# One transformer layer with parallel mixers, differential attention and squared-ReLU feed-forward

A Trainium2 kernel in Tile, and a series of changes to it. Each change is traced through the code, then its result is given.

The kernel splits fp32 operands into a high and a low F32R part and forms most products with three matmuls (`mm3`) into PSUM. Convolution, gating, Fourier and attention work is interleaved through `tick`, which runs queued side work, and through `fill`, which pops pieces of the output projection from `fillers` during `attention`. The feed-forward part computes 32 blocks with `up`, squares the ReLU, and adds pairs of blocks to the residual tiles `x2` with `down`. SBUF and PSUM tiles share slots by tag, mostly one slot per tag, with three for `stg`, eight for each `small` tag, two for `big`, three for `sm` and one for `av`. TensorE work is kept in program order by `mm` and `tr`; the other engines are mostly ordered by data dependencies and by the release of slots.

## The inputs

The reference program's inputs, by name, type and shape:

~~~text
x: float32 [1, 1024, 1024]
norm1_g: float32 [1, 1024]
w_in: float32 [1, 1024, 2048]
lam_q1: float32 [1, 32]
lam_k1: float32 [1, 32]
lam_q2: float32 [1, 32]
lam_k2: float32 [1, 32]
subln_g: float32 [1, 64]
conv_dw_w: float32 [1, 31, 256]
conv_dw_b: float32 [1, 256]
conv_ln_g: float32 [1, 256]
conv_ln_b: float32 [1, 256]
conv_pw_w: float32 [1, 256, 256]
conv_pw_b: float32 [1, 256]
fnet_w: float32 [1, 4, 64, 64]
fnet_b: float32 [1, 256]
sgu_ln_g: float32 [1, 256]
sgu_ln_b: float32 [1, 256]
sgu_w: float32 [1, 4, 128, 128]
sgu_b: float32 [1, 4, 128]
w_out: float32 [1, 1024, 1024]
norm2_g: float32 [1, 1024]
w_up: float32 [1, 1024, 4096]
w_down: float32 [1, 4096, 1024]
final_g: float32 [1024]
~~~

## The kernel

This version passes the check below. Parts that the changes do not touch are left out, as marked.

~~~python
import math
from contextlib import ExitStack
import numpy as np
import concourse.bass as bass
import concourse.tile as tile
from concourse import mybir
from concourse.masks import make_identity
F32 = mybir.dt.float32
F32R = mybir.dt.float32r
BF16 = mybir.dt.bfloat16
AF = mybir.ActivationFunctionType
ALU = mybir.AluOpType
AX = mybir.AxisListType
PSUM = bass.MemoryType.PSUM
DRAM = bass.MemoryType.DRAM
P = 128
S = 1024
D = 1024
NB = 8
HEADS = 4
TAPS = 31
PAD = 15
DFF = 4096
EPS = 1e-6
SCALE = 32 ** -0.5
LAM_INIT = 0.8 - 0.6 * math.exp(-0.3 * 0)
HALF = math.sqrt(0.5)
NVEC = 77
SL = 44
F15 = 3
G = 1
class Trunk:
    def __init__(self, ctx, tc, io):
        self.tc, self.nc, self.io = tc, tc.nc, io
        self.sb = ctx.enter_context(tc.tile_pool(name="sb", bufs=1))
        self.ps = ctx.enter_context(tc.tile_pool(name="ps", bufs=1, space=PSUM))
        self.dr = ctx.enter_context(tc.tile_pool(name="dr", bufs=1, space=DRAM))
        self.n = 0
        self.turn = 0
        self.wturn = 0
        self.pinned = False
        self.ticks = 0
        self.side = {}
        self.fillers = []
    def t(self, tag, shape, dt=F32, bufs=1):
        self.n += 1
        return self.sb.tile(shape, dt, tag=tag, name=f"{tag}_{self.n}", bufs=bufs)
    def big(self):
        self.n += 1
        return self.ps.tile([P, 1024], F32, tag="big", name=f"big_{self.n}", bufs=2)
    def sm(self, tag="sm"):
        self.n += 1
        return self.ps.tile([P, 512], F32, tag=tag, name=f"{tag}_{self.n}", bufs=3 if tag == "sm" else 1)
    def bank(self, tags):
        self.turn += 1
        return self.sm(tags[self.turn % len(tags)])
    def small(self, w, bufs=8):
        return self.t(f"c{w}", [P, w], F32, bufs=bufs)
    def at(self, tick, *fns):
        self.side.setdefault(tick, []).extend(fns)
    def tick(self):
        for f in self.side.pop(self.ticks, []):
            f()
        self.ticks += 1
    def fill(self, n=1):
        for _ in range(n):
            if self.fillers:
                self.fillers.pop(0)()
    def mm(self, *a, **k):
        self.tc.keep_in_program_order(self.nc.tensor.matmul(*a, **k))
    def tr(self, out, in_):
        self.tc.keep_in_program_order(self.nc.tensor.transpose(out, in_, self.ident))
    def split(self, src, hi, lo, eng=None):
        self.pin(self.nc.scalar.copy(hi, src))
        self.pin((eng or self.nc.vector).tensor_tensor(lo, src, hi.bitcast(F32), op=ALU.subtract))
    def pin(self, inst):
        if self.pinned:
            self.tc.keep_in_program_order(inst)
    def mm3(self, out, lh, ll, rh, rl, start, stop):
        self.mm(out, lh, rh, start=start, stop=False)
        self.mm(out, lh, rl, start=False, stop=False)
        self.mm(out, ll, rh, start=False, stop=stop)
    def power(self, out, in_, w):
        self.pin(self.nc.gpsimd.tensor_tensor(out, in_, self.mhalf[:, :w], op=ALU.pow))
    def rstd_of(self, ss, n, w=1):
        v = self.small(w)
        self.pin(self.nc.vector.tensor_scalar(v, ss, 1.0 / n, EPS, op0=ALU.mult, op1=ALU.add))
        r = self.small(w)
        self.power(r, v, w)
        return r
    def biased(self, src, b, hi, lo):
        self.nc.scalar.activation(hi, src, AF.Identity, bias=b)
        self.nc.vector.scalar_tensor_tensor(lo, src, b, hi.bitcast(F32), op0=ALU.add, op1=ALU.subtract)
    def wslots(self):
        self.wturn ^= 1
        return [f"W{4 * self.wturn + x}" for x in range(4)]
    def weights(self, dram, j):
        slots = self.wslots()
        w, todo = [], []
        for h in range(2):
            hi = self.t(slots[h], [P, 4, 256], F32R)
            lo = self.t(slots[2 + h], [P, 4, 256], F32R)
            st = self.t("stg", [P, 4, 256], F32, bufs=3)
            self.pin(self.nc.sync.dma_start(st, dram[j, :, 4 * h:4 * h + 4, :]))
            todo.append(lambda eng=self.nc.gpsimd, st=st, hi=hi, lo=lo: self.split(st, hi, lo, eng))
            w += [(hi[:, k, :], lo[:, k, :]) for k in range(4)]
        return w, todo
    def constants(self):
        nc, io = self.nc, self.io
# ... lines 110 to 113 left out
        self.vec = self.t("vec", [P, NVEC])
        nc.sync.dma_start(self.vec, io["vec"])
        self.identb = self.t("identb", [P, P], BF16)
        nc.vector.tensor_copy(self.identb, self.ident)
# ... lines 118 to 120 left out
        self.diag = self.t("diag", [P, HEADS, P], BF16)
        nc.gpsimd.dma_start(self.diag, io["diag"])
        v = self.vec
        self.dw_w = [v[:, 0:31], v[:, 31:62]]
# ... lines 125 to 131 left out
        self.qst = self.dr.tile([8, 112, S], F32, name="qst", tag="qst")
        self.kst = self.dr.tile([8, 112, S], F32, name="kst", tag="kst")
        self.vst = self.dr.tile([HEADS, P, NB, P], F32, name="vst", tag="vst")
    def bias_rows(self):
        keep = self.tc.keep_in_program_order
        for m in range(8):
            keep(self.nc.sync.dma_start(self.qst[m, 96:112, :], self.io["qbias"][m // 2]))
            keep(self.nc.sync.dma_start(self.kst[m, 96:112, :], self.io["kbias"]))
    def lam(self):
        nc, io = self.nc, self.io
        lv = self.t("lamv", [P, 4, 32])
        keep = self.tc.keep_in_program_order
        keep(nc.sync.dma_start(lv, io["lamv"].partition_broadcast(P)))
        keep(nc.vector.tensor_tensor(lv[:, 0:2, :], lv[:, 0:2, :], lv[:, 2:4, :], op=ALU.mult))
        d = self.small(2)
        nc.vector.tensor_reduce(d, lv[:, 0:2, :], axis=AX.X, op=ALU.add)
        e = self.small(2)
        nc.scalar.activation(e, d, AF.Exp)
        self.neglam = self.t("neglam", [P, 1])
        nc.vector.tensor_scalar(self.neglam, e[:, 1:2], -LAM_INIT, None, op0=ALU.add)
        nc.vector.tensor_tensor(self.neglam, self.neglam, e[:, 0:1], op=ALU.subtract)
    def norm(self, xt, xn, gain):
        nc = self.nc
        ss = self.small(1)
        self.pin(nc.scalar.activation(xn, xt, AF.Square, accum_out=ss))
        r = self.rstd_of(ss, D)
        self.pin(nc.vector.scalar_tensor_tensor(xn, xt, r, gain, op0=ALU.mult, op1=ALU.mult))
    def transposed(self, tags):
        return [[self.t(tags[2 * q + x], [P, 2, 512], F32R) for x in range(2)] for q in range(4)]
    def xb(self, x, k, tb):
        return self.xt[tb // 4][k // 2][x][:, k % 2, tb % 4 * P:tb % 4 * P + P]
    def transpose_in(self, xn, tb, qs, banks):
        pvs = [pt.rearrange("p (k t) -> p k t", k=2) for pt in banks]
        for q, pv in zip(qs, pvs):
            for i, x in enumerate(xn):
                for k in range(2):
                    c = 2 * q + k
                    self.tr(pv[:, k, i * P:(i + 1) * P], x[:, c * P:(c + 1) * P])
        ts = slice(tb % 4 * P, tb % 4 * P + 2 * P)
        for q, pv in zip(qs, pvs):
            hi, lo = self.xt[tb // 4][q]
            self.split(pv, hi[:, :, ts], lo[:, :, ts])
    def columns(self):
        w = self.ahead
        if self.groups:
            self.ahead, todo = self.weights(self.io["w_in"], self.groups.pop(0))
            for f in todo:
                f()
        return w
    def cols_transposed(self, w, j):
        out = self.big()
        cs = slice(j * P, j * P + P)
        for h in range(2):
            ts = slice(512 * h, 512 * h + 512)
            for k in range(8):
                hi, lo = self.xt[h][k // 2]
                self.mm3(out[:, ts], w[k][0][:, cs], w[k][1][:, cs], hi[:, k % 2, :], lo[:, k % 2, :], k == 0, k == 7)
                if k % 4 == 3:
                    self.tick()
        return out
    def cols_tokens(self, w, tb):
        out = self.sm()[:, 0:256]
        for k in range(8):
            self.mm3(out, self.xb(0, k, tb), self.xb(1, k, tb), w[k][0], w[k][1], k == 0, k == 7)
        return out
# ... lines 197 to 230 left out
    def mixer_d_u(self, w, tbs):
        if self.ticks == 0:
            self.u = [self.t(f"T{17 + h}", [P, 4, 256]) for h in range(2)]
        for tb in tbs:
            pt = self.cols_tokens(w, tb)
            self.pin(self.nc.scalar.copy(self.u[tb // 4][:, tb % 4, :], pt))
            self.tick()
# ... lines 238 to 266 left out
    def mixer_d_load(self):
        nc, io = self.nc, self.io
        self.sguw = self.t("T15", [P, 2, 4, P], F32R)
        st = self.t("stg", [P, 4, P], F32, bufs=3)
        nc.sync.dma_start(st, io["sgu_wT"])
        self.split(st, self.sguw[:, 0], self.sguw[:, 1])
    def mixer_d_gate(self, g):
        nc = self.nc
        pt = self.bank(("av", "sm"))
        ps = pt.rearrange("p (n c) -> p n c", n=8)
        gs = slice(64 * g, 64 * g + 64)
        for h in range(2):
            self.mm3(ps[:, 4 * h:4 * h + 4, :], self.sguw[:, 0, g, :], self.sguw[:, 1, g, :],
                     self.vh[h][:, :, gs], self.vl[h][:, :, gs], True, True)
        for h in range(2):
            ug = self.u[h][:, :, gs]
            nc.vector.scalar_tensor_tensor(ug, ps[:, 4 * h:4 * h + 4, :], self.sgu_b[g], ug, op0=ALU.add, op1=ALU.mult)
    def mixer_d_out(self, c, h):
        if c == h == 0:
            tags = ["T7", "T8", "T5", "T6"]
            self.yd = [[self.t(tags[2 * i + x], [P, S], F32R) for x in range(2)] for i in range(2)]
        pt = self.bank(("av", "sm"))
        for i in range(4):
            self.tr(pt[:, i * P:(i + 1) * P], self.u[h][:, i, c * P:(c + 1) * P])
        ts = slice(512 * h, 512 * h + 512)
        self.split(pt, self.yd[c][0][:, ts], self.yd[c][1][:, ts])
# ... lines 293 to 308 left out
    def conv_tap(self, c, j):
        nc, z = self.nc, self.z[c]
        if j == 0:
            self.acc.append(self.t(f"T{3 + c}", [P, S]))
            nc.vector.tensor_scalar(self.acc[c], z[:, 0:S], self.dw_w[c][:, 0:1], self.dw_b[c], op0=ALU.mult, op1=ALU.add)
        else:
            nc.vector.scalar_tensor_tensor(self.acc[c], z[:, j:j + S], self.dw_w[c][:, j:j + 1], self.acc[c],
                                           op0=ALU.mult, op1=ALU.add)
    def mixer_b_load(self):
        nc, io = self.nc, self.io
        self.pw = self.t("T1", [P, 2, 2, 256], F32R)
        st = self.t("stg", [P, 2, 256], F32, bufs=3)
        nc.sync.dma_start(st, io["conv_pw_w"])
        self.split(st, self.pw[:, 0], self.pw[:, 1])
# ... lines 323 to 344 left out
    def mixer_b_silu(self, c, h):
        nc = self.nc
        if c == h == 0:
            self.zh = [self.t(f"T{12 + i}", [P, S], F32R) for i in range(2)]
            self.zl = [self.t(f"T{3 + i}", [P, S], F32R) for i in range(2)]
        pt = self.bank(("av", "sm"))
        for i in range(4):
            self.tr(pt[:, i * P:(i + 1) * P], self.xc[h][:, i, c * P:(c + 1) * P])
        z2 = self.sq.rearrange("p a b c -> p (a b c)")[:, 512 * (c % 2):512 * (c % 2) + 512]
        nc.scalar.activation(z2, pt, AF.Silu, bias=self.ln_b[c], scale=self.ln_g[c])
        ts = slice(512 * h, 512 * h + 512)
        self.split(z2, self.zh[c][:, ts], self.zl[c][:, ts])
    def mixer_b_out(self, c, h):
        if c == h == 0:
            tags = ["T17", "T18", "T9", "T10"]
            self.yb = [[self.t(tags[2 * i + x], [P, S], F32R) for x in range(2)] for i in range(2)]
        pt = self.sm()
        ts = slice(512 * h, 512 * h + 512)
        cs = slice(c * P, c * P + P)
        for k in range(2):
            self.mm3(pt, self.pw[:, 0, k, cs], self.pw[:, 1, k, cs], self.zh[k][:, ts], self.zl[k][:, ts], k == 0, k == 1)
        self.biased(pt, self.pw_b[c], self.yb[c][0][:, ts], self.yb[c][1][:, ts])
# ... lines 367 to 384 left out
    def v_cols(self):
        nc = self.nc
        w = self.columns()
        for tb in range(NB):
            pt = self.cols_tokens(w, tb)
            vv = self.t("avs", [P, HEADS, P], F32R, bufs=2)
            src = pt.rearrange("p (h c) -> p h c", h=HEADS)
            self.split(src, vv[:, :, 0:64], vv[:, :, 64:128])
            nc.sync.dma_start(self.vst[:, :, tb, :].rearrange("h p x -> p h x"), vv.bitcast(F32))
            self.tick()
    def mixer_c_cols(self):
        w = self.columns()
        tags = ["T9", "T10", "T11", "T12"]
        self.ct = [[self.t(tags[2 * c + x], [P, S], F32R) for x in range(2)] for c in range(2)]
        for c in range(2):
            ps = self.cols_transposed(w, c)
            self.split(ps, self.ct[c][0], self.ct[c][1])
    def mixer_c_load(self):
        nc, io = self.nc, self.io
        self.fc = self.t("T14", [P, 2, P], F32R)
        nc.gpsimd.dma_start(self.fc, io["dft_ch"])
        self.nyq = self.t("nyq", [P, 2], F32R)
        nc.gpsimd.dma_start(self.nyq, io["nyq"])
    def mixer_c_channels(self, q):
        if q == 0:
            self.x1 = [self.t(("T13", "T0")[h], [P, 4, 256]) for h in range(2)]
        pt = self.sm()
        for i in range(2):
            ts = slice((2 * q + i) * P, (2 * q + i + 1) * P)
            for c in range(2):
                self.mm3(pt[:, 256 * i + c * P:256 * i + (c + 1) * P], self.ct[c][0][:, ts], self.ct[c][1][:, ts],
                         self.fc[:, 0, :], self.fc[:, 1, :], True, True)
        self.nc.scalar.copy(self.x1[q // 2][:, 2 * (q % 2):2 * (q % 2) + 2, :], pt.rearrange("p (i c) -> p i c", i=2))
# ... lines 418 to 463 left out
    def mixer_c_positions(self, pr, which):
# ... lines 465 to 470 left out
        def stat(ref):
            i, j = ref
            return self.csh[i][:, j, cs], self.csl[i][:, j, cs]
        for r in (0, 4):
            self.mm3(pv[:, r, :], *stat(cosr[r]), tc[:, 0, r, :], tc[:, 1, r, :], True, True)
        for r in (2, 1, 3):
            rr = slice(r, 9 - r, 8 - 2 * r)
            self.mm3(pv[:, rr, :], *stat(cosr[r]), tc[:, 0, rr, :], tc[:, 1, rr, :], True, False)
            self.mm3(pv[:, rr, :], *stat(sinr[r]), ts[:, 0, rr, :], ts[:, 1, rr, :], False, True)
        hi, lo = ((self.ah, self.al), (self.bh, self.bl))[which]
        self.split(pv.rearrange("p r k -> p k r"), hi[:, pr, 0:512].rearrange("p (k r) -> p k r", r=8),
                   lo[:, pr, 0:512].rearrange("p (k r) -> p k r", r=8))
        if which == 0:
            pn = self.sm("av")[0:n, 0:2]
            lh, ll = stat(cosr[0])
            self.mm(pn, lh, self.nyq, start=True, stop=False)
            self.mm(pn, ll, self.nyq, start=False, stop=True)
            self.split(pn, hi[:, pr, 512:514], lo[:, pr, 512:514])
    def mixer_c_out(self, pr, half):
        if pr == half == 0:
            tags = ["T15", "T11", "T19", "T20"]
            self.yc = [[self.t(tags[2 * c + x], [P, S], F32R) for x in range(2)] for c in range(2)]
        fw = self.fw
        ws = slice(pr * P, pr * P + P)
        ks = slice(half, half + 512)
        pt = self.sm()
        self.mm3(pt, fw[0:66, 0, 0, ws], fw[0:66, 0, 1, ws], self.ah[:, pr, ks], self.al[:, pr, ks], True, False)
        m = fw[:, 1] if half == 0 else self.fwn
        self.mm3(pt, m[0:62, 0, ws], m[0:62, 1, ws], self.bh[:, pr, ks], self.bl[:, pr, ks], False, True)
        os = slice(0, 512) if half == 0 else slice(1023, 511, -1)
        self.biased(pt, self.fn_b[pr], self.yc[pr][0][:, os], self.yc[pr][1][:, os])
    def load_k(self, h, tags):
        self.ks[h] = []
        for m in range(2):
            kt = self.t(tags[m], [112, S], F32R, bufs=3 if tags[m] == "stg" else 1)
            self.nc.sync.dma_start(kt.bitcast(F32), self.kst[2 * h + m])
            self.ks[h].append(kt)
    def load_v(self, h):
        v = self.t(f"X{4 + h % 2}", [P, NB, P], F32R)
        self.nc.sync.dma_start(v.bitcast(F32), self.vst[h])
        self.vs[h] = v
    def load_q(self, h, half, tag):
        self.qt[h] = self.t(tag, [112, 2, 512], F32R, bufs=3 if tag == "stg" else 1)
        self.nc.sync.dma_start(self.qt[h].bitcast(F32), self.qst[2 * h:2 * h + 2, :, 512 * half:512 * half + 512].rearrange("m r t -> r m t"))
    def scores(self, n, step):
        nc = self.nc
        h, pr = 2 * (n // 8) + n % 2, n % 8 // 2
        i, m = divmod(step, 2)
        if step == 0:
            if n == 0:
                self.load_k(0, ("stg", "stg"))
                self.load_q(0, 0, "stg")
            else:
                if n == 2 or pr == 0:
                    self.load_k(h, (f"X{2 * (h % 2)}", f"X{2 * (h % 2) + 1}"))
                if n == 2 or pr % 2 == 0:
                    self.load_q(h, pr // 2, f"X{6 + h % 2}")
                if pr == 0:
                    self.load_v(h)
            self.st[n] = dict(h=h, pr=pr, sums=[None, None], rec=[None, None], w=[[None, None], [None, None]])
        st = self.st[n]
        qb = 2 * pr + i
        if m == 0:
            st["sums"][i] = self.small(2)
        sc = self.big()
        q = self.qt[h][:, m, (qb % 4) * P:(qb % 4 + 1) * P]
        for kh in range(2):
            own = qb - 4 * kh
            if not 0 <= own < 4:
                parts = [(0, 4)]
            else:
                parts = [x for x in ((0, own), (own, own + 1), (own + 1, 4)) if x[0] < x[1]]
            for x, y in parts:
                cs = slice(512 * kh + P * x, 512 * kh + P * y)
                dg = x == own and y == own + 1
                self.mm(sc[:, cs], q, self.ks[h][m][:, cs], start=True, stop=not dg)
                if dg:
                    self.mm(sc[:, cs], self.identb, self.diag[:, h, :], start=False, stop=True)
        nm = self.small(1)
        nc.vector.tensor_reduce(nm, sc, axis=AX.X, op=ALU.max, negate=True)
        if m == 0:
            tag = self.p1.pop(0)
            self.p1.append(tag)
        else:
            tag = f"W{4 + i}"
        p = self.t(tag, [P, S])
        nc.scalar.activation(p, sc, AF.Exp, bias=nm, accum_out=st["sums"][i][:, m:m + 1])
        st["w"][i][m] = p
        if m == 1:
            self.combine(n, i)
    def combine(self, n, i):
        nc = self.nc
        st = self.st[n]
        sums = st["sums"][i]
        rec = st["rec"][i] = self.small(2)
        nc.vector.reciprocal(rec, sums)
        cc = self.small(1)
        nc.vector.scalar_tensor_tensor(cc, sums[:, 0:1], self.neglam, rec[:, 1:2], op0=ALU.mult, op1=ALU.mult)
        p1, p2 = st["w"][i]
        if i == 1:
            nc.vector.scalar_tensor_tensor(p1, p2, cc, p1, op0=ALU.mult, op1=ALU.add)
        else:
            nc.gpsimd.tensor_scalar(p2, p2, cc, 0.0, op0=ALU.mult, op1=ALU.add)
            nc.gpsimd.tensor_tensor(p1, p1, p2, op=ALU.add)
    def turned(self, n, kp):
        st = self.st[n]
        pv = self.sm().rearrange("p (k q) -> p k q", k=2)
        for i in range(2):
            for kk in range(2):
                kb = 2 * kp + kk
                self.tr(pv[:, kk, i * P:(i + 1) * P], st["w"][i][0][:, kb * P:(kb + 1) * P])
        wt = self.t(("X12", "X13")[kp % 2], [P, 2, 2, 256], F32R)
        self.split(pv, wt[:, 0], wt[:, 1])
        st["wt"] = st.get("wt", []) + [wt]
    def apply(self, n, kp):
        st = self.st[n]
        if kp == 0:
            st["av"] = self.sm("av")
        av, v, wt = st["av"], self.vs[st["h"]], st["wt"][kp]
        for kk in range(2):
            kb = 2 * kp + kk
            if kb > 0:
                self.mm(av[0:64, 0:256], v[:, kb, 0:64], wt[:, 1, kk, :], start=False, stop=False)
            self.mm(av[:, 0:256], v[:, kb, :], wt[:, 0, kk, :], start=kb == 0, stop=kb == 7)
            if kb == 0:
                self.mm(av[0:64, 0:256], v[:, kb, 0:64], wt[:, 1, kk, :], start=False, stop=False)
        if kp == 3:
            st["avs"] = self.t("avs", [P, 256], F32, bufs=2)
            self.nc.scalar.copy(st["avs"], av[:, 0:256])
    def heads_out(self, n):
        nc = self.nc
        st = self.st[n]
        po = self.sm()
        for i in range(2):
            self.mm(po[:, 64 * i:64 * i + 64], st["avs"][:, i * P:(i + 1) * P], self.fold, start=True, stop=True)
        ss = self.small(2)
        oo = self.t("oo", [P, P], F32, bufs=2)
        nc.scalar.copy(oo, po[:, 0:P])
        junk = self.t("junk", [P, P], F32)
        for i in range(2):
            nc.scalar.activation(junk[:, 64 * i:64 * i + 64], oo[:, 64 * i:64 * i + 64], AF.Square,
                                 scale=st["rec"][i][:, 0:1], accum_out=ss[:, i:i + 1])
        st["oo"], st["r"] = oo, self.rstd_of(ss, 64, 2)
    def heads_scaled(self, n):
        st = self.st.pop(n)
        h, pr = st["h"], st["pr"]
        for i in range(2):
            qb = 2 * pr + i
            self.nc.vector.tensor_scalar(self.ya[qb // 4][:, qb % 4, 64 * h:64 * h + 64], st["oo"][:, 64 * i:64 * i + 64],
                                         st["rec"][i][:, 0:1], st["r"][:, i:i + 1], op0=ALU.mult, op1=ALU.mult)
    def attention(self):
        N = 4 * HEADS
        ahead = 6
        a = {pr: self.w_out_a(pr) for pr in range(4)}
        for n in range(N):
            for kp in range(4):
                m, step = divmod(4 * n + kp + ahead, 4)
                if m < N:
                    self.scores(m, step)
                self.turned(n, kp)
                if n > 0:
                    if kp == 1:
                        self.heads_out(n - 1)
                    if kp == 3:
                        self.heads_scaled(n - 1)
                x = 4 * n + kp
                if x < SL:
                    self.fill(64 * (x + 1) // SL - 64 * x // SL)
                elif n < 15:
                    self.fill(1)
                else:
                    self.fill(F15)
                if n == 14 and kp == 2:
                    for f in range(3):
                        self.up_weights(f)
                if kp > 0:
                    self.apply(n, kp - 1)
            self.apply(n, 3)
            if n == 10:
                self.fillers += a[0][:5] + [lambda: None] * G + a[0][5:]
            if n == 12:
                self.fillers += a[1][:5] + [lambda: None] * G + a[1][5:]
            if n == 14:
                b = self.up_parts(0, 0)
                self.fillers += a[2][:1] + b[:1] + a[2][1:5] + b[1:] + a[2][5:]
        self.tail = a[3]
    def attended(self, pr):
        nc, ya = self.nc, self.ya
        pv = self.sm().rearrange("p (c q) -> p c q", c=2)
        for c in range(2):
            for i in range(2):
                qb = 2 * pr + i
                self.tr(pv[:, c, i * P:(i + 1) * P], ya[qb // 4][:, qb % 4, c * P:(c + 1) * P])
        yt = self.yt[pr] = self.t("stg", [P, 2, 2, 256], F32R, bufs=3)
        nc.scalar.activation(yt[:, 0], pv, AF.Copy, scale=self.subln_s)
        nc.vector.scalar_tensor_tensor(yt[:, 1], pv, self.subln_s, yt[:, 0].bitcast(F32), op0=ALU.mult, op1=ALU.subtract)
    def w_out_bcd(self):
        nc, io = self.nc, self.io
        tags = ["T0", "T1", "T2", "T3", "T4", "T12", "T13", "T16"]
        self.x2 = [None] * NB
        ys = self.yb + self.yc + self.yd
        box = {}
        def load(j):
            for x in range(3):
                w = self.t(self.wring[(3 * j + x) % 6], [P, 2, 2, 256], F32R)
                st = self.t("stg", [P, 2, 256], F32, bufs=3)
                nc.sync.dma_start(st, io["w_out"][j, :, 2 + 2 * x:4 + 2 * x, :])
                self.split(st, w[:, 0], w[:, 1], nc.gpsimd)
                box[j] = box.get(j, []) + [(w[:, 0, k, :], w[:, 1, k, :]) for k in range(2)]
        def part(j, tb, half):
            ts = slice(tb * P, tb * P + P)
            if half == 0:
                if tb == 0:
                    load(j + 1) if j < 3 else self.w_out_a_weights()
                if j == 0:
                    self.x2[tb] = self.t(tags[tb], [P, D])
                    nc.sync.dma_start(self.x2[tb], io["x"][tb * P:(tb + 1) * P, :])
                box["pt"] = self.sm()
            pt, w = box["pt"], box[j]
            for k in range(3 * half, 3 * half + 3):
                self.mm3(pt[:, :256], ys[k][0][:, ts], ys[k][1][:, ts], w[k][0], w[k][1], k == 0, k == 5)
            if half == 1:
                xs = self.x2[tb][:, 256 * j:256 * j + 256]
                nc.vector.tensor_tensor(xs, pt[:, :256], xs, op=ALU.add)
        load(0)
        return [lambda j=j, tb=tb, half=half: part(j, tb, half) for j in range(4) for tb in range(NB) for half in range(2)]
    def w_out_a_weights(self):
        nc, io = self.nc, self.io
        self.wa = []
        for k in range(2):
            hi = self.t(self.wring[2 * k], [P, D], F32R)
            lo = self.t(self.wring[2 * k + 1], [P, D], F32R)
            st = self.t("stg", [P, D], F32, bufs=3)
            nc.sync.dma_start(st.rearrange("p (j c) -> p j c", j=4), io["w_out"][:, :, k, :].rearrange("j p c -> p j c"))
            self.split(st, hi, lo, nc.gpsimd)
            self.wa.append((hi, lo))
        self.p1.remove("gain")
        self.gain = self.t("gain", [P, D])
        nc.sync.dma_start(self.gain, io["norm2_g"].partition_broadcast(P))
    def w_out_a(self, pr):
        nc = self.nc
        xn = []
        def rows(i, j):
            yt, wa = self.yt[pr], self.wa
            tb = 2 * pr + i
            ts = slice(i * P, i * P + P)
            pt = self.sm()
            cs = slice(512 * j, 512 * j + 512)
            for k in range(2):
                self.mm3(pt, yt[:, 0, k, ts], yt[:, 1, k, ts], wa[k][0][:, cs], wa[k][1][:, cs], k == 0, k == 1)
            nc.vector.tensor_tensor(self.x2[tb][:, cs], pt, self.x2[tb][:, cs], op=ALU.add)
            if j == 1:
                xn.append(self.t("stg", [P, D], F32, bufs=3))
                self.norm(self.x2[tb], xn[i], self.gain)
        def turn(q):
            if pr % 2 == 0 and q == 0:
                tags = (("T5", "T6", "T7", "T8", "T9", "T10", "T11", "T15"),
                        ("T17", "T18", "T19", "T20", "X0", "X1", "X4", "X6"))[pr // 2]
                self.xt[pr // 2] = self.transposed(tags)
            self.transpose_in(xn, 2 * pr, [q], [self.sm() if pr < 3 else self.bank(("sm", "av"))])
        return [lambda: self.attended(pr)] + [lambda i=i, j=j: rows(i, j) for i in range(2) for j in range(2)] + [
            lambda q=q: turn(q) for q in range(4)]
    def up_weights(self, f):
        i = f % 2
        tags = ("X2", "X3") if f == 2 else (f"W{4 + 2 * i}", f"W{5 + 2 * i}")
        wu = [self.t(tag, [P, 8, P], F32R) for tag in tags]
        st = self.t("stg", [P, 8, P], F32, bufs=3)
        self.nc.sync.dma_start(st, self.io["w_up"][f])
        self.split(st, wu[0], wu[1])
        self.wu[f] = wu
    def down_weights(self, f):
        i = f % 2
        wd = [self.t(f"W{2 * i + x}", [P, D], F32R) for x in range(2)]
        st = self.t("stg", [P, D], F32, bufs=3)
        self.nc.sync.dma_start(st, self.io["w_down"][f])
        self.split(st, wd[0], wd[1])
        self.wd[f] = wd
    def up(self, f, h, parts=range(4)):
        nc = self.nc
        if h == 0 and 0 in parts:
            if f == 2:
                self.ups[f] = [self.sm(), self.sm()]
            else:
                up = self.big()
                self.ups[f] = [up[:, 0:512], up[:, 512:1024], up]
        up, wu = self.ups[f], self.wu[f]
        for q in parts:
            hi, lo = self.xt[h][q]
            for k in (2 * q, 2 * q + 1):
                self.mm3(up[h], wu[0][:, k, :], wu[1][:, k, :], hi[:, k % 2, :], lo[:, k % 2, :], k == 0, k == 7)
        if h == 1:
            r = self.t(("X13", "X14")[f % 2], [P, S])
            if f == 2:
                for i in range(2):
                    nc.scalar.activation(r[:, 512 * i:512 * i + 512], up[i], AF.Relu)
            else:
                nc.scalar.activation(r, up[2], AF.Relu)
            nc.vector.tensor_tensor(r, r, r, op=ALU.mult)
            gh = self.t(f"X{7 + f % 3}", [P, S], F32R)
            gl = self.t(f"X{10 + f % 3}", [P, S], F32R)
            self.split(r, gh, gl)
            self.gs[f] = gh, gl
    def down(self, f, tb):
        ts = slice(tb * P, tb * P + P)
        for j in range(2):
            cs = slice(512 * j, 512 * j + 512)
            pt = self.bank(("sm", "sm", "sm", "av"))
            for i in range(2):
                g, d = self.gs[f + i], self.wd[f + i]
                self.mm3(pt, g[0][:, ts], g[1][:, ts], d[0][:, cs], d[1][:, cs], i == 0, i == 1)
            self.nc.vector.tensor_tensor(self.x2[tb][:, cs], pt, self.x2[tb][:, cs], op=ALU.add)
    def up_parts(self, f, h):
        return [lambda q=q: self.up(f, h, (q,)) for q in range(4)]
    def merged(self, a, b):
        out = []
        for i, x in enumerate(a):
            out += [x] + b[i * len(b) // len(a):(i + 1) * len(b) // len(a)]
        return out + (b if not a else [])
    def mlp(self):
        last = DFF // P - 2
        self.heads_out(15)
        self.heads_scaled(15)
        self.fill(len(self.fillers))
        a, b = self.tail, self.up_parts(1, 0) + self.up_parts(2, 0)
        for f in b[:2] + a[:1] + b[2:3] + a[1:3] + b[3:4] + a[3:5] + b[4:8] + a[5:]:
            f()
        self.up(0, 1)
        self.up(1, 1)
        for f in range(0, last + 2, 2):
            for i in range(2):
                self.down_weights(f + i)
                if f < last and f + i > 0:
                    self.up_weights(f + 2 + i)
            if f == 0:
                self.up(2, 1)
            elif f < last:
                self.up(f + 2, 0)
            for tb in range(NB):
                self.down(f, tb)
                if f == last:
                    self.final(tb)
            if f < last:
                if f > 0:
                    self.up(f + 2, 1)
                self.up(f + 3, 0)
                self.up(f + 3, 1)
    def final(self, tb):
        nc, io = self.nc, self.io
        if tb == 0:
            self.gain = self.t("gain", [P, D])
            nc.sync.dma_start(self.gain, io["final_g"].partition_broadcast(P))
        o = self.t(("X2", "X3")[tb % 2], [P, D])
        self.norm(self.x2[tb], o, self.gain)
        nc.sync.dma_start(io["out"][tb * P:(tb + 1) * P, :], o)
    def run(self):
        self.constants()
        self.groups = [6, 4, 3, 7, 5, 0, 1, 2]
        for x in range(2 * TAPS):
            self.at(20 + 4 * x // 7, lambda x=x: self.conv_tap(x // TAPS, x % TAPS))
        self.at(26, self.mixer_d_load, self.mixer_c_load, self.bias_rows, self.lam)
        for g in range(4):
            self.at(39 + g, lambda g=g: self.mixer_d_gate(g))
        for x in range(4):
            self.at(43 + x, lambda x=x: self.mixer_d_out(x // 2, x % 2))
        for q in range(4):
            self.at(43 + q, lambda q=q: self.mixer_c_channels(q))
        self.at(46, self.mixer_c_eight)
        for x in range(4):
            self.at(52 + x, lambda x=x: self.mixer_c_positions(x // 2, x % 2))
        self.at(50, self.mixer_b_load)
        for x in range(4):
            self.at(56 + x, lambda x=x: self.mixer_c_out(x // 2, x % 2))
        for q in range(4):
            self.at(56 + q, lambda q=q: self.mixer_b_norm(q))
        for x in range(4):
            self.at(60 + x, lambda x=x: self.mixer_b_silu(x % 2, x // 2))
        for x in range(2):
            self.at(62 + x, lambda x=x: self.scores(0, x))
        self.phase_x()
        self.mixer_b_cols()
        self.mixer_d_v()
        self.mixer_c_cols()
        self.qk_cols(0)
        self.qk_cols(1)
        self.st, self.vs, self.ks, self.qt, self.yt = {}, {}, {}, {}, {}
        self.p1 = ["T14", "gain", "X8", "X9", "X10", "X11"]
        self.subln_s = self.t("sublns", [P, 1])
        self.nc.vector.tensor_scalar(self.subln_s, self.subln, 1.0 - LAM_INIT, None, op0=ALU.mult)
        self.v_cols()
        assert not self.side
        self.wring = ["W0", "W1", "W2", "W3", "W6", "W7"]
        self.load_v(0)
        self.ya = [self.t(("X14", "X15")[i], [P, 4, 256]) for i in range(2)]
        for x in range(4):
            self.scores(*divmod(2 + x, 4))
            self.mixer_b_out(x // 2, x % 2)
        self.fillers += self.w_out_bcd()
        self.wu, self.wd, self.ups, self.gs = {}, {}, {}, {}
        self.attention()
        self.mlp()
def _f32r(a):
    b = np.ascontiguousarray(a, np.float32).view(np.uint32).astype(np.uint64)
    b = (b + 0x7FF + ((b >> 12) & 1)) & 0xFFFFF000
    return b.astype(np.uint32).view(np.float32)
def _pair(a):
    hi = _f32r(a.astype(np.float32))
    lo = _f32r((a - hi.astype(np.float64)).astype(np.float32))
    return hi, lo
def _constants():
    c = {}
    ch = np.arange(64)[:, None]
    cos = np.cos(2 * np.pi * ch * np.arange(33) / 64)
    sin = np.sin(2 * np.pi * ch * np.arange(1, 32) / 64)
# ... lines 884 to 887 left out
    c["dft_ch"] = np.stack(_pair(m), 1)
    b = np.arange(128)[:, None, None]
    r = np.arange(8)[None, :, None]
    k = 8 * np.arange(64)[None, None, :] + r
    ang = 2 * np.pi * ((b * k) % 1024) / 1024
    sg = np.where(r > 4, 1.0, -1.0)
    tabs = [np.cos(ang), sg * np.sin(ang), np.sin(ang), -sg * np.cos(ang)]
    c["dft_pos"] = np.stack([np.stack(_pair(t / 256), 1) for t in tabs])
    c["nyq"] = np.repeat(((-1.0) ** np.arange(128) / 256)[:, None], 2, 1).astype(np.float32)
    slopes = [2.0 ** (-8.0 * (i + 1) / HEADS) for i in range(HEADS)]
    pos = np.arange(S)
    ind = (pos[None, :] // P == np.arange(NB)[:, None]).astype(np.float64)
    sign = np.sign(pos[None, :] // P - np.arange(NB)[:, None])
    c["kbias"] = np.concatenate([ind, ind * pos], 0).astype(np.float32)
    c["qbias"] = np.stack([np.concatenate([-s * sign * pos, s * sign], 0) for s in slopes]).astype(np.float32)
    d = np.abs(np.arange(P)[:, None] - np.arange(P)[None, :])
    c["diag"] = np.stack([-s * d for s in slopes], 1).astype(np.float32)
    return c
def _layouts(a):
    o = {}
    f = lambda n: np.asarray(a[n])
    o["x"] = f("x")[0]
    for n in ("norm1_g", "norm2_g"):
        o[n] = f(n)[0]
    o["final_g"] = f("final_g")
    for n in ("w_in", "w_out"):
        w = f(n)[0]
        o[n] = w.reshape(8, P, w.shape[1] // 256, 256).transpose(2, 1, 0, 3)
    o["w_up"] = f("w_up")[0].reshape(8, P, DFF // P, P).transpose(2, 1, 0, 3)
    o["w_down"] = f("w_down")[0].reshape(DFF // P, P, D)
    o["lamv"] = np.stack([f(n)[0] for n in ("lam_q1", "lam_q2", "lam_k1", "lam_k2")])
    o["sgu_gb"] = np.stack([f("sgu_ln_g")[0], f("sgu_ln_b")[0]])
    o["sgu_wT"] = f("sgu_w")[0].transpose(2, 0, 1)
    o["conv_pw_w"] = f("conv_pw_w")[0].reshape(2, P, 256).transpose(1, 0, 2)
    two = lambda n: f(n)[0].reshape(2, P).T
    dw = f("conv_dw_w")[0].reshape(TAPS, 2, P).transpose(2, 1, 0).reshape(P, 2 * TAPS)
    sub = np.tile(f("subln_g")[0], 2)[:, None]
# ... lines 925 to 936 left out
    o["fnet_w4"] = w4.reshape(66, 4, 256)
    return {n: np.ascontiguousarray(v) for n, v in o.items()}
def kernel(**inputs):
    import concourse.bacc as bacc
    from concourse.bass_utils import run_bass_kernel_spmd
    nc = bacc.Bacc("TRN2", target_bir_lowering=False, num_devices=1)
    arrays, io = {}, {}
    for name, a in {**_layouts(inputs), **_constants()}.items():
        a = np.ascontiguousarray(a)
        arrays[f"in_{name}_dram"] = a
        io[name] = nc.dram_tensor(f"in_{name}_dram", a.shape, mybir.dt.from_np(a.dtype), kind="ExternalInput").ap()
    io["out"] = nc.dram_tensor("out_0_dram", (S, D), F32, kind="ExternalOutput").ap()
    with tile.TileContext(nc, schedule_with_timeline_sim=True) as tc, ExitStack() as ctx:
        Trunk(ctx, tc, io).run()
    r = run_bass_kernel_spmd(nc, [arrays], core_ids=[0])
    return r.results[0]["out_0_dram"].reshape(1, S, D)
~~~

## The check

Each version is built for the chip and then run in the instruction-level simulator with its race detector on. The run must end, and the outputs must be finite and agree with the reference within bounds. A version can fail by a data race (a PSUM bank conflict among them), a semaphore race, a deadlock, NaN or inf, wrong values, a read of memory that it has not written, or a refusal by the build. The simulator fills memory that was never written with NaN and refuses most reads of bytes that still belong to an earlier tile. Tile gives a tile its slot at its first write; tiles of one tag take their slots in the order in which the code first writes them, while other ready work may be reordered; a deadlock over slots is found when the kernel is built.

## Change 1, to the kernel above

~~~diff
--- before.py
+++ after.py
@@ -739,7 +739,7 @@
         self.split(st, wu[0], wu[1])
         self.wu[f] = wu
     def down_weights(self, f):
-        i = f % 2
+        i = f % 2 + 2 * (f > self.last + 1)
         wd = [self.t(f"W{2 * i + x}", [P, D], F32R) for x in range(2)]
         st = self.t("stg", [P, D], F32, bufs=3)
         self.nc.sync.dma_start(st, self.io["w_down"][f])
@@ -766,18 +766,19 @@
             else:
                 nc.scalar.activation(r, up[2], AF.Relu)
             nc.vector.tensor_tensor(r, r, r, op=ALU.mult)
-            gh = self.t(f"X{7 + f % 3}", [P, S], F32R)
-            gl = self.t(f"X{10 + f % 3}", [P, S], F32R)
+            end = f > self.last + 2
+            gh = self.t("X2" if end else f"X{7 + f % 3}", [P, S], F32R)
+            gl = self.t("X3" if end else f"X{10 + f % 3}", [P, S], F32R)
             self.split(r, gh, gl)
             self.gs[f] = gh, gl
-    def down(self, f, tb):
+    def down(self, fs, tb):
         ts = slice(tb * P, tb * P + P)
         for j in range(2):
             cs = slice(512 * j, 512 * j + 512)
             pt = self.bank(("sm", "sm", "sm", "av"))
-            for i in range(2):
-                g, d = self.gs[f + i], self.wd[f + i]
-                self.mm3(pt, g[0][:, ts], g[1][:, ts], d[0][:, cs], d[1][:, cs], i == 0, i == 1)
+            for f in fs:
+                g, d = self.gs[f], self.wd[f]
+                self.mm3(pt, g[0][:, ts], g[1][:, ts], d[0][:, cs], d[1][:, cs], f == fs[0], f == fs[-1])
             self.nc.vector.tensor_tensor(self.x2[tb][:, cs], pt, self.x2[tb][:, cs], op=ALU.add)
     def up_parts(self, f, h):
         return [lambda q=q: self.up(f, h, (q,)) for q in range(4)]
@@ -787,7 +788,7 @@
             out += [x] + b[i * len(b) // len(a):(i + 1) * len(b) // len(a)]
         return out + (b if not a else [])
     def mlp(self):
-        last = DFF // P - 2
+        last = self.last
         self.heads_out(15)
         self.heads_scaled(15)
         self.fill(len(self.fillers))
@@ -796,30 +797,37 @@
             f()
         self.up(0, 1)
         self.up(1, 1)
-        for f in range(0, last + 2, 2):
+        for f in range(0, last, 2):
             for i in range(2):
                 self.down_weights(f + i)
-                if f < last and f + i > 0:
+                if f + i > 0:
                     self.up_weights(f + 2 + i)
             if f == 0:
                 self.up(2, 1)
-            elif f < last:
+            else:
                 self.up(f + 2, 0)
             for tb in range(NB):
-                self.down(f, tb)
-                if f == last:
-                    self.final(tb)
-            if f < last:
-                if f > 0:
-                    self.up(f + 2, 1)
-                self.up(f + 3, 0)
-                self.up(f + 3, 1)
+                self.down((f, f + 1), tb)
+            if f > 0:
+                self.up(f + 2, 1)
+            self.up(f + 3, 0)
+            self.up(f + 3, 1)
+        for i in range(2):
+            self.down_weights(last + i)
+            self.up_weights(last + 2 + i)
+        for f in (last + 2, last + 3):
+            self.up(f, 0)
+            self.up(f, 1)
+            self.down_weights(f)
+        for tb in range(NB):
+            self.down(range(last, last + 4), tb)
+            self.final(tb)
     def final(self, tb):
         nc, io = self.nc, self.io
         if tb == 0:
             self.gain = self.t("gain", [P, D])
             nc.sync.dma_start(self.gain, io["final_g"].partition_broadcast(P))
-        o = self.t(("X2", "X3")[tb % 2], [P, D])
+        o = self.t(("T5", "T6", "T7", "T8", "T9", "T10", "T11", "T15")[tb], [P, D])
         self.norm(self.x2[tb], o, self.gain)
         nc.sync.dma_start(io["out"][tb * P:(tb + 1) * P, :], o)
     def run(self):
@@ -866,6 +874,7 @@
             self.mixer_b_out(x // 2, x % 2)
         self.fillers += self.w_out_bcd()
         self.wu, self.wd, self.ups, self.gs = {}, {}, {}, {}
+        self.last = DFF // P - 4
         self.attention()
         self.mlp()
 def _f32r(a):
~~~

The change takes the last four feed-forward blocks out of the paired loop and sums them in one `down` pass per token block, with `W4` to `W7`, `X2`, `X3` and the `T` tags holding the extra tiles. Two things are to be checked: whether `down_weights` refills `W4` to `W7` only after `up` has read them, and whether the four live `gs` pairs occupy separate slots.

`self.last` is 28. The loop's final trip, `f` 26, ends with `up` on blocks 28 and 29, the last readers of `W4` to `W7` before the closing pass. The closing pass then loads `down_weights` 28 and 29 into `W0` to `W3`, already read by `down((26, 27), tb)`, and `up_weights` 30 and 31 into `W4` to `W7`. For block 30 both `up` calls precede `down_weights(f)`, whose index is 0 + 2, so it takes `W4` and `W5`; block 31 has index 3 and takes `W6` and `W7`. Each refill waits only for matmuls earlier in program order.

Blocks 28, 29 and 30 put `gh`/`gl` in `X8`/`X11`, `X9`/`X12` and `X7`/`X10`; for 31 `end` is true and gives `X2`/`X3`. The previous `X7`/`X10` pair, block 27, was read by `down((26, 27), tb)`, and the `X2`/`X3` weights of block 2 by `up(2, 1)`. Eight tiles sit in eight tags. `final` reuses the tags of `xt[0]`, last read by `up(31, 0)`. Blocks 0 to 27 are added in pairs and 28 to 31 in one sum, each once.

Verdict: it passes the check.

Result: the version passed the check.

## Change 2, on top of change 1

~~~diff
--- before.py
+++ after.py
@@ -739,7 +739,7 @@
         self.split(st, wu[0], wu[1])
         self.wu[f] = wu
     def down_weights(self, f):
-        i = f % 2 + 2 * (f > self.last + 1)
+        i = f % 2 + 2 * (f > self.last)
         wd = [self.t(f"W{2 * i + x}", [P, D], F32R) for x in range(2)]
         st = self.t("stg", [P, D], F32, bufs=3)
         self.nc.sync.dma_start(st, self.io["w_down"][f])
@@ -813,14 +813,14 @@
             self.up(f + 3, 0)
             self.up(f + 3, 1)
         for i in range(2):
-            self.down_weights(last + i)
-            self.up_weights(last + 2 + i)
-        for f in (last + 2, last + 3):
-            self.up(f, 0)
-            self.up(f, 1)
-            self.down_weights(f)
+            self.down_weights(last - 1 + i)
+            self.up_weights(last + 1 + i)
+        for i in range(2):
+            self.up(last + 1 + i, 0)
+            self.up(last + 1 + i, 1)
+            self.down_weights(last + 1 + i)
         for tb in range(NB):
-            self.down(range(last, last + 4), tb)
+            self.down(range(last - 1, last + 3), tb)
             self.final(tb)
     def final(self, tb):
         nc, io = self.nc, self.io
@@ -874,7 +874,7 @@
             self.mixer_b_out(x // 2, x % 2)
         self.fillers += self.w_out_bcd()
         self.wu, self.wd, self.ups, self.gs = {}, {}, {}, {}
-        self.last = DFF // P - 4
+        self.last = DFF // P - 3
         self.attention()
         self.mlp()
 def _f32r(a):
~~~

The change sets `self.last` one higher and lowers the offsets in the closing four-block pass and in `down_weights` to match. Two things are to be checked: whether `range(0, last, 2)` and the closing pass together add each block to `x2` exactly once, and whether the `gs` tiles of the four blocks read together have different tags under `end = f > self.last + 2`.

With `self.last` 29, `range(0, last, 2)` runs `f` up to 28, so the loop calls `down((28, 29), tb)` and also `up` for 30 and 31. The closing pass reads `range(last - 1, last + 3)`, blocks 28 to 31. Blocks 28 and 29 would be added to `x2` twice.

`end` needs `f` above 31 and is never true. Block 28 takes `X8`/`X11`, 29 `X9`/`X12`, 30 `X7`/`X10`, and 31 again `X8`/`X11`, each tag with one slot. In the loop `up(31, 1)` writes `r` in `X14` and must split it into `X8`, which block 28 keeps until the closing `down` has read it for `tb` 7. The closing `down` for `tb` 0 also reads block 31, as recomputed by the closing `up(31, 1)`. That call's `r` needs `X14`, held until the first split has finished.

So the split waits for the `tb` 7 matmuls, they stand behind those of `tb` 0, these wait for the second `r`, and that waits for the split. The build stops here, before the doubled sum can give a wrong value.

Verdict: it deadlocks.

Result: the version deadlocked.

~~~text
DeadlockException: Deadlock detected!
Tile X8_1590_9338 (needed by I-9340, InstTensorCopy from kernel.py::74) is waiting for a slot of tag 'X8' of pool 'sb' (bufs=1); all of that tag's slots are held by X8_1550_9018.
Tile X14_1612_9477 (needed by I-9478, InstActivation from kernel.py::767) is waiting for a slot of tag 'X14' of pool 'sb' (bufs=1); all of that tag's slots are held by X14_1589_9335.
If the tiles on a line above must be live at the same time, raise bufs= for their tag or give some of them another tag.
  line 958, in kernel: with tile.TileContext(nc, schedule_with_timeline_sim=True) as tc, ExitStack() as ctx:
~~~

## Change 3, to the kernel above

~~~diff
--- before.py
+++ after.py
@@ -629,20 +629,21 @@
                     self.scores(m, step)
                 self.turned(n, kp)
                 if n > 0:
-                    if kp == 1:
+                    if kp == 2:
                         self.heads_out(n - 1)
                     if kp == 3:
                         self.heads_scaled(n - 1)
-                x = 4 * n + kp
-                if x < SL:
-                    self.fill(64 * (x + 1) // SL - 64 * x // SL)
-                elif n < 15:
+                if n < 10:
+                    self.fill()
+                elif n == 14:
+                    if kp == 2:
+                        for f in range(3):
+                            self.up_weights(f)
+                    if kp >= 2:
+                        self.fillers += self.up_parts(0, 0)[2 * kp - 4:2 * kp - 2]
+                    self.fill(3)
+                else:
                     self.fill(1)
-                else:
-                    self.fill(F15)
-                if n == 14 and kp == 2:
-                    for f in range(3):
-                        self.up_weights(f)
                 if kp > 0:
                     self.apply(n, kp - 1)
             self.apply(n, 3)
~~~

The change moves `heads_out(n - 1)` from `kp == 1` to `kp == 2`, slows the early fillers, and queues `up_parts(0, 0)` during `n == 14`. Two things are to be checked: whether the eight `c2` slots suffice for the live `sums`, `rec` and `rstd_of` tiles at the new place, and whether `ups[0]` holds one complete sum given every place that queues `up_parts(0, 0)`.

`small(2)` gives tag `c2` eight slots. `sums[i]` is held until `combine`, and each `rec` until `heads_scaled` of its block. With `ahead` 6, by `n` 1, `kp` 2 blocks 0, 1 and 2 have written two `rec` each: six slots. `scores(3, 0)` then takes a seventh for `sums[0]`, and the `ss` of `heads_out(0)`, now behind it, takes the eighth. `rstd_of` wants a ninth for `v`.

No holder can leave. `ss` is read by the write of `v`. `sums[0]` of block 3 needs `combine(3, 0)`, whose `rec` is a later `c2` tile and cannot be written before `v`. Block 0's `rec` need `heads_scaled(0)`, which reads the `r` computed from `v`; those of blocks 1 and 2 need later `heads_out` calls with later `c2` tiles.

`up_parts(0, 0)` is queued by the new lines at `n` 14 and again through `b`. `fill` pops from the front, so the second group takes a fresh `big` tile and `ups[0]` ends as one full sum; matmuls are only repeated. The `c2` circle, at `n` 1, stops the build.

Verdict: it deadlocks.

Result: the version deadlocked.

~~~text
DeadlockException: Deadlock detected!
Tile X0_602_3413 (needed by I-3414, InstDMACopy from kernel.py::506) is waiting for a slot of tag 'X0' of pool 'sb' (bufs=1); all of that tag's slots are held by X0_374_2447.
Tile X1_603_3415 (needed by I-3416, InstDMACopy from kernel.py::506) is waiting for a slot of tag 'X1' of pool 'sb' (bufs=1); all of that tag's slots are held by X1_375_2449.
Tile X2_642_3578 (needed by I-3579, InstDMACopy from kernel.py::506) is waiting for a slot of tag 'X2' of pool 'sb' (bufs=1); all of that tag's slots are held by X2_331_2297.
Tile X3_643_3580 (needed by I-3581, InstDMACopy from kernel.py::506) is waiting for a slot of tag 'X3' of pool 'sb' (bufs=1); all of that tag's slots are held by X3_332_2299.
[cut]
~~~

## Change 4, on top of change 1

This one passes the check and is taken as given; a later change starts from it.

~~~diff
--- before.py
+++ after.py
@@ -766,7 +766,7 @@
             else:
                 nc.scalar.activation(r, up[2], AF.Relu)
             nc.vector.tensor_tensor(r, r, r, op=ALU.mult)
-            end = f > self.last + 2
+            end = f == self.last + 3
             gh = self.t("X2" if end else f"X{7 + f % 3}", [P, S], F32R)
             gl = self.t("X3" if end else f"X{10 + f % 3}", [P, S], F32R)
             self.split(r, gh, gl)
~~~

## Change 5, on top of change 4

~~~diff
--- before.py
+++ after.py
@@ -813,14 +813,14 @@
             self.up(f + 3, 0)
             self.up(f + 3, 1)
         for i in range(2):
-            self.down_weights(last + i)
-            self.up_weights(last + 2 + i)
-        for f in (last + 2, last + 3):
-            self.up(f, 0)
-            self.up(f, 1)
-            self.down_weights(f)
+            self.down_weights(last - 1 + i)
+            self.up_weights(last + 1 + i)
+        for i in range(2):
+            self.up(last + 1 + i, 0)
+            self.up(last + 1 + i, 1)
+            self.down_weights(last + 1 + i)
         for tb in range(NB):
-            self.down(range(last, last + 4), tb)
+            self.down(range(last - 1, last + 3), tb)
             self.final(tb)
     def final(self, tb):
         nc, io = self.nc, self.io
~~~

The change lowers by one the block indices in the closing loads, `up` calls and four-block `down`, leaving `self.last`, `down_weights` and `end` as they are. Two things are to be checked: whether the loop and the closing pass together add every block to `x2` exactly once, and whether the four blocks read together have distinct `W` slots for `wd` and distinct `X` slots for `gs`.

`self.last` is 28, so the loop adds blocks 0 to 27, and the closing `range(last - 1, last + 3)` adds 27 to 30. Block 27 would be counted twice and block 31 never.

`down_weights` moves past `W3` only for `f` above 29. Block 27 therefore takes `W2`/`W3`, 28 `W0`/`W1`, 29 `W2`/`W3` again, and 30 `W4`/`W5`. Each tag has one slot. `wd[27]` keeps `W2` until the closing `down` has used it for `tb` 7. Yet `down` for `tb` 0 multiplies with `wd[29]` after `wd[28]`, and `mm` keeps program order, so the `tb` 7 matmuls stand behind one that needs `wd[29]`. The split that fills `wd[29]` waits for `W2`, `W2` waits for `tb` 7, and `tb` 7 waits for that split.

`gs` closes a second circle: `end` asks for block 31, so 27 and 30 both take `X7`/`X10`, and `gs[30]` waits for readers of `gs[27]` that are queued behind its own. The build deadlocks on `W2` and `X7`, so the wrong sum is never computed.

Verdict: it deadlocks.

Result: the version deadlocked.

~~~text
DeadlockException: Deadlock detected!
Tile W2_1572_9158 (needed by I-9162, InstTensorCopy from kernel.py::74) is waiting for a slot of tag 'W2' of pool 'sb' (bufs=1); all of that tag's slots are held by W2_1556_9078.
Tile X7_1577_9216 (needed by I-9218, InstTensorCopy from kernel.py::74) is waiting for a slot of tag 'X7' of pool 'sb' (bufs=1); all of that tag's slots are held by X7_1518_8810.
If the tiles on a line above must be live at the same time, raise bufs= for their tag or give some of them another tag.
  line 958, in kernel: with tile.TileContext(nc, schedule_with_timeline_sim=True) as tc, ExitStack() as ctx:
~~~

## Change 6, to the kernel above

~~~diff
--- before.py
+++ after.py
@@ -26,9 +26,6 @@
 LAM_INIT = 0.8 - 0.6 * math.exp(-0.3 * 0)
 HALF = math.sqrt(0.5)
 NVEC = 77
-SL = 44
-F15 = 3
-G = 1
 class Trunk:
     def __init__(self, ctx, tc, io):
         self.tc, self.nc, self.io = tc, tc.nc, io
@@ -38,6 +35,7 @@
         self.n = 0
         self.turn = 0
         self.wturn = 0
+        self.shared = False
         self.pinned = False
         self.ticks = 0
         self.side = {}
@@ -92,7 +90,8 @@
         self.nc.scalar.activation(hi, src, AF.Identity, bias=b)
         self.nc.vector.scalar_tensor_tensor(lo, src, b, hi.bitcast(F32), op0=ALU.add, op1=ALU.subtract)
     def wslots(self):
-        self.wturn ^= 1
+        if not self.shared:
+            self.wturn ^= 1
         return [f"W{4 * self.wturn + x}" for x in range(4)]
     def weights(self, dram, j):
         slots = self.wslots()
@@ -552,7 +551,7 @@
             tag = self.p1.pop(0)
             self.p1.append(tag)
         else:
-            tag = f"W{4 + i}"
+            tag = f"W{4 + qb % 4}"
         p = self.t(tag, [P, S])
         nc.scalar.activation(p, sc, AF.Exp, bias=nm, accum_out=st["sums"][i][:, m:m + 1])
         st["w"][i][m] = p
@@ -629,30 +628,30 @@
                     self.scores(m, step)
                 self.turned(n, kp)
                 if n > 0:
-                    if kp == 1:
+                    if kp == 2:
                         self.heads_out(n - 1)
                     if kp == 3:
                         self.heads_scaled(n - 1)
-                x = 4 * n + kp
-                if x < SL:
-                    self.fill(64 * (x + 1) // SL - 64 * x // SL)
-                elif n < 15:
+                if n < 10:
+                    self.fill()
+                elif n == 14:
+                    if kp == 2:
+                        for f in range(3):
+                            self.up_weights(f)
+                    if kp >= 2:
+                        self.fillers += self.up_parts(0, 0)[2 * kp - 4:2 * kp - 2]
+                    self.fill(3)
+                else:
                     self.fill(1)
-                else:
-                    self.fill(F15)
-                if n == 14 and kp == 2:
-                    for f in range(3):
-                        self.up_weights(f)
                 if kp > 0:
                     self.apply(n, kp - 1)
             self.apply(n, 3)
             if n == 10:
-                self.fillers += a[0][:5] + [lambda: None] * G + a[0][5:]
+                self.fillers += a[0]
             if n == 12:
-                self.fillers += a[1][:5] + [lambda: None] * G + a[1][5:]
+                self.fillers += a[1]
             if n == 14:
-                b = self.up_parts(0, 0)
-                self.fillers += a[2][:1] + b[:1] + a[2][1:5] + b[1:] + a[2][5:]
+                self.fillers += a[2]
         self.tail = a[3]
     def attended(self, pr):
         nc, ya = self.nc, self.ya
@@ -671,35 +670,36 @@
         ys = self.yb + self.yc + self.yd
         box = {}
         def load(j):
-            for x in range(3):
-                w = self.t(self.wring[(3 * j + x) % 6], [P, 2, 2, 256], F32R)
-                st = self.t("stg", [P, 2, 256], F32, bufs=3)
-                nc.sync.dma_start(st, io["w_out"][j, :, 2 + 2 * x:4 + 2 * x, :])
-                self.split(st, w[:, 0], w[:, 1], nc.gpsimd)
-                box[j] = box.get(j, []) + [(w[:, 0, k, :], w[:, 1, k, :]) for k in range(2)]
-        def part(j, tb, half):
+            slots = self.wslots()
+            box["w"] = []
+            for h in range(2):
+                hi = self.t(slots[h], [P, 3, 256], F32R)
+                lo = self.t(slots[2 + h], [P, 3, 256], F32R)
+                st = self.t("stg", [P, 3, 256], F32, bufs=3)
+                nc.sync.dma_start(st, io["w_out"][j, :, 2 + 3 * h:5 + 3 * h, :])
+                self.split(st, hi, lo, nc.gpsimd)
+                box["w"] += [(hi[:, k, :], lo[:, k, :]) for k in range(3)]
+        def part(j, tb):
             ts = slice(tb * P, tb * P + P)
-            if half == 0:
-                if tb == 0:
-                    load(j + 1) if j < 3 else self.w_out_a_weights()
-                if j == 0:
-                    self.x2[tb] = self.t(tags[tb], [P, D])
-                    nc.sync.dma_start(self.x2[tb], io["x"][tb * P:(tb + 1) * P, :])
-                box["pt"] = self.sm()
-            pt, w = box["pt"], box[j]
-            for k in range(3 * half, 3 * half + 3):
+            if j == 0:
+                self.x2[tb] = self.t(tags[tb], [P, D])
+                nc.sync.dma_start(self.x2[tb], io["x"][tb * P:(tb + 1) * P, :])
+            pt, w = self.sm(), box["w"]
+            for k in range(6):
                 self.mm3(pt[:, :256], ys[k][0][:, ts], ys[k][1][:, ts], w[k][0], w[k][1], k == 0, k == 5)
-            if half == 1:
-                xs = self.x2[tb][:, 256 * j:256 * j + 256]
-                nc.vector.tensor_tensor(xs, pt[:, :256], xs, op=ALU.add)
-        load(0)
-        return [lambda j=j, tb=tb, half=half: part(j, tb, half) for j in range(4) for tb in range(NB) for half in range(2)]
+            xs = self.x2[tb][:, 256 * j:256 * j + 256]
+            nc.vector.tensor_tensor(xs, pt[:, :256], xs, op=ALU.add)
+        pieces = []
+        for j in range(4):
+            pieces += [lambda j=j: load(j), lambda: None] + [lambda j=j, tb=tb: part(j, tb) for tb in range(NB)]
+        return pieces + [self.w_out_a_weights]
     def w_out_a_weights(self):
         nc, io = self.nc, self.io
+        slots = self.wslots()
         self.wa = []
         for k in range(2):
-            hi = self.t(self.wring[2 * k], [P, D], F32R)
-            lo = self.t(self.wring[2 * k + 1], [P, D], F32R)
+            hi = self.t(slots[k], [P, D], F32R)
+            lo = self.t(slots[2 + k], [P, D], F32R)
             st = self.t("stg", [P, D], F32, bufs=3)
             nc.sync.dma_start(st.rearrange("p (j c) -> p j c", j=4), io["w_out"][:, :, k, :].rearrange("j p c -> p j c"))
             self.split(st, hi, lo, nc.gpsimd)
@@ -858,7 +858,7 @@
         self.nc.vector.tensor_scalar(self.subln_s, self.subln, 1.0 - LAM_INIT, None, op0=ALU.mult)
         self.v_cols()
         assert not self.side
-        self.wring = ["W0", "W1", "W2", "W3", "W6", "W7"]
+        self.shared, self.wturn = True, 0
         self.load_v(0)
         self.ya = [self.t(("X14", "X15")[i], [P, 4, 256]) for i in range(2)]
         for x in range(4):
@@ -867,6 +867,7 @@
         self.fillers += self.w_out_bcd()
         self.wu, self.wd, self.ups, self.gs = {}, {}, {}, {}
         self.attention()
+        self.shared = False
         self.mlp()
 def _f32r(a):
     b = np.ascontiguousarray(a, np.float32).view(np.uint32).astype(np.uint64)
~~~

The change keeps the `w_out` weights in `W0` to `W3`, spreads `p2` over `W4` to `W7`, regroups the fillers, and moves `heads_out(n - 1)` to `kp == 2`. Two things are to be checked: whether each `W` slot's last reader can finish before its next tile is written, and whether eight `c2` slots cover the `sums`, `rec` and `rstd_of` tiles live at `heads_out`.

With `shared` set and `wturn` 0, `wslots` returns `W0` to `W3` for every `load(j)` and for `w_out_a_weights`. In `pieces` each later load stands behind the eight `part` calls that read the previous weights, so its slots come free from earlier matmuls. `p2` takes `W4`/`W5` for even `pr` and `W6`/`W7` for odd, and only `combine`, in the same `scores` call, reads it. `up_weights` refills these four at `n` 14, `kp` 2, one step after the final `scores(15, 3)`. The `W` slots hold.

Tag `c2` has eight slots. At `n` 1, `kp` 2, `scores` has written `rec` twice for each of blocks 0, 1 and 2, and `scores(3, 0)` adds `sums[0]`: seven. Only then does `heads_out(0)` write `ss`, the eighth, and `rstd_of` needs a ninth for `v`. `ss` stays until `v` is written. `sums[0]` stays until `combine(3, 0)`, whose `rec` follows `v` in tag order. Block 0's `rec` wait for `heads_scaled(0)`, which needs the result of `v`; those of blocks 1 and 2 wait for later `heads_out` calls. Nothing can release a slot, and the build deadlocks.

Verdict: it deadlocks.

Result: the version deadlocked.

~~~text
DeadlockException: Deadlock detected!
Tile X0_609_3544 (needed by I-3545, InstDMACopy from kernel.py::505) is waiting for a slot of tag 'X0' of pool 'sb' (bufs=1); all of that tag's slots are held by X0_366_2407.
Tile X1_610_3546 (needed by I-3547, InstDMACopy from kernel.py::505) is waiting for a slot of tag 'X1' of pool 'sb' (bufs=1); all of that tag's slots are held by X1_367_2409.
Tile X2_651_3749 (needed by I-3750, InstDMACopy from kernel.py::505) is waiting for a slot of tag 'X2' of pool 'sb' (bufs=1); all of that tag's slots are held by X2_331_2297.
Tile X3_652_3751 (needed by I-3752, InstDMACopy from kernel.py::505) is waiting for a slot of tag 'X3' of pool 'sb' (bufs=1); all of that tag's slots are held by X3_332_2299.
[cut]
~~~

## Change 7, to the kernel above

~~~diff
--- before.py
+++ after.py
@@ -728,7 +728,7 @@
                         ("T17", "T18", "T19", "T20", "X0", "X1", "X4", "X6"))[pr // 2]
                 self.xt[pr // 2] = self.transposed(tags)
             self.transpose_in(xn, 2 * pr, [q], [self.sm() if pr < 3 else self.bank(("sm", "av"))])
-        return [lambda: self.attended(pr)] + [lambda i=i, j=j: rows(i, j) for i in range(2) for j in range(2)] + [
+        return [lambda: self.attended(pr)] + [lambda i=i, j=j: rows(i, j) for i in range(2) for j in range(2)] + [lambda: None] * 1 + [
             lambda q=q: turn(q) for q in range(4)]
     def up_weights(self, f):
         i = f % 2
@@ -789,11 +789,12 @@
     def mlp(self):
         last = DFF // P - 2
         self.heads_out(15)
+        self.fillers = self.merged(self.fillers, self.up_parts(1, 0))
+        self.fill(3)
         self.heads_scaled(15)
         self.fill(len(self.fillers))
-        a, b = self.tail, self.up_parts(1, 0) + self.up_parts(2, 0)
-        for f in b[:2] + a[:1] + b[2:3] + a[1:3] + b[3:4] + a[3:5] + b[4:8] + a[5:]:
-            f()
+        self.fillers = self.merged(self.tail, self.up_parts(2, 0))
+        self.fill(len(self.fillers))
         self.up(0, 1)
         self.up(1, 1)
         for f in range(0, last + 2, 2):
~~~

The change adds an empty piece before the `turn` pieces of `w_out_a` and interleaves the remaining fillers and the tail with `up_parts(1, 0)` and `up_parts(2, 0)`. Two things are to be checked: whether the three `stg` slots serve `yt`, `xn` and the `up_weights` staging in their new order, and whether the `big` and `sm` slots suffice while several `ups` sums are open.

Each token pair in `w_out_a` uses three `stg` tiles: `yt`, read by the four `rows` pieces, and two `xn`, read through the last `turn`. At `n` 14, `kp` 2, `yt[1]` and one `xn` are held. The three `up_weights` tiles pass singly through the third slot, because their splits write `W4` to `W7`, `X2` and `X3`, whose earlier readers all precede. The second `xn` follows. `merged` keeps the order of its first list and `fill` empties `fillers` before the tail is queued, so pair 2's `turn` pieces end before `attended(3)`, which also stays behind `heads_scaled(15)`. `up_parts` takes no `stg`.

`ups[0]` and `ups[1]` fill the two `big` slots; the last `scores` call stands at `n` 14, `kp` 1, before either, and `up(0, 1)` and `up(1, 1)` free them. `ups[2]` takes one `sm` slot after the tail's `rows(0, 1)`; its second `sm` tile is first written, and so takes its slot, in `up(2, 1)`. Until then two `sm` slots and `av` remain. Each later `rows` or `turn` piece takes one bank, which a vector add or a split empties without needing a later matmul. `up(2, 1)` then follows with `xt[1]` complete and releases the two `sm` tiles.

Verdict: it passes the check.

Result: the version passed the check.
